# A change to a kernel

A Trainium2 kernel in raw Bass. Each change is traced through the code before it is run; then its result is given, and at the end why.

## The inputs

From the reference program:

~~~python
D_MODEL = 2048
BATCH = 1
SEQ = 512
DEPTH = 1
D_MIX = D_MODEL
W_POOL = D_MIX // 4
W_CONV = D_MIX // 4
W_DSA = D_MIX // 4
W_NSA = D_MIX - W_POOL - W_CONV - W_DSA
HEAD_DIM = 128
POOL_WINDOWS = (2, 4, 8, 16)
N_POOL_GROUPS = len(POOL_WINDOWS)
POOL_GROUP = W_POOL // N_POOL_GROUPS
CONV_WIDTH = 31
DSA_HEADS = W_DSA // HEAD_DIM
IDX_HEADS = 8
IDX_DIM = 64
DSA_TOPK_MAX = 256
NSA_HEADS = W_NSA // HEAD_DIM
NSA_CMP_BLOCK = 32
NSA_CMP_STRIDE = 16
NSA_SEL_BLOCK = 64
NSA_SEL_TOPK = 16
NSA_WINDOW = 512
Q_BLOCK = 128
D_FF = ((8 * D_MODEL + 3 * 256 - 1) // (3 * 256)) * 256
DN_ALPHA = (2 * DEPTH) ** 0.25
DN_BETA = (8 * DEPTH) ** -0.25
ATTN_SCALE = HEAD_DIM ** -0.5
IDX_SCALE = (IDX_HEADS * IDX_DIM) ** -0.5
IN_SIZES = (
    W_POOL,
    W_CONV, W_CONV,
    W_DSA, HEAD_DIM, HEAD_DIM,
    IDX_HEADS * IDX_DIM, IDX_DIM, IDX_HEADS,
    W_NSA,
    HEAD_DIM, HEAD_DIM,
    HEAD_DIM, HEAD_DIM,
    HEAD_DIM, HEAD_DIM,
    NSA_HEADS * 3,
)
def setup_inputs(seed: int = 0) -> dict:
    key = jax.random.key(seed)
    ks = jax.random.split(key, 24)
    L = DEPTH
    def nrm(k, shape, scale):
        return jax.random.normal(k, shape, jnp.float32) * scale
    return {
        'x': nrm(ks[0], (BATCH, SEQ, D_MODEL), 1.0),
        'w_in': nrm(ks[1], (L, D_MODEL, D_IN), D_MODEL ** -0.5),
        'w_out': nrm(ks[2], (L, D_MIX, D_MODEL), D_MIX ** -0.5 * DN_BETA),
        'pool_w': nrm(ks[3], (L, N_POOL_GROUPS, POOL_GROUP, POOL_GROUP), POOL_GROUP ** -0.5),
        'pool_scale': 1.0 + nrm(ks[4], (L, W_POOL), 0.1),
        'conv_w': nrm(ks[5], (L, CONV_WIDTH, W_CONV), CONV_WIDTH ** -0.5),
        'conv_b': nrm(ks[6], (L, W_CONV), 0.02),
        'conv_ln_g': 1.0 + nrm(ks[7], (L, W_CONV), 0.05),
        'conv_ln_b': nrm(ks[8], (L, W_CONV), 0.02),
        'conv_pw_w': nrm(ks[9], (L, W_CONV, W_CONV), W_CONV ** -0.5),
        'conv_pw_b': nrm(ks[10], (L, W_CONV), 0.02),
        'cmp_pos_k': nrm(ks[11], (L, NSA_CMP_BLOCK, HEAD_DIM), 0.1),
        'cmp_pos_v': nrm(ks[12], (L, NSA_CMP_BLOCK, HEAD_DIM), 0.1),
        'cmp_k_w1': nrm(ks[13], (L, NSA_CMP_BLOCK * HEAD_DIM, HEAD_DIM), (NSA_CMP_BLOCK * HEAD_DIM) ** -0.5),
        'cmp_k_w2': nrm(ks[14], (L, HEAD_DIM, HEAD_DIM), HEAD_DIM ** -0.5),
        'cmp_v_w1': nrm(ks[15], (L, NSA_CMP_BLOCK * HEAD_DIM, HEAD_DIM), (NSA_CMP_BLOCK * HEAD_DIM) ** -0.5),
        'cmp_v_w2': nrm(ks[16], (L, HEAD_DIM, HEAD_DIM), HEAD_DIM ** -0.5),
        'ln1_g': 1.0 + nrm(ks[17], (L, D_MODEL), 0.05),
        'ln1_b': nrm(ks[18], (L, D_MODEL), 0.02),
        'ln2_g': 1.0 + nrm(ks[19], (L, D_MODEL), 0.05),
        'ln2_b': nrm(ks[20], (L, D_MODEL), 0.02),
        'w_gate_up': nrm(ks[21], (L, D_MODEL, 2 * D_FF), D_MODEL ** -0.5),
        'w_down': nrm(ks[22], (L, D_FF, D_MODEL), D_FF ** -0.5 * DN_BETA),
    }
def setup_inputs(seed=0):
    import zlib
    import numpy as np
    out = dict(_drawn_inputs(seed))
    spreads = {}
    factors = {'conv_b': 8.0,
     'conv_ln_g': 6.256,
     'conv_ln_b': 24.303,
     'conv_pw_b': 8.0,
     'cmp_pos_k': 8.0,
     'cmp_pos_v': 7.445,
     'cmp_k_w1': 4.116,
     'cmp_k_w2': 4.119,
     'ln1_b': 2.731,
     'ln2_b': 2.875,
     'pool_scale': 3.813}
    for name, (base, spread) in spreads.items():
        noise = np.random.default_rng([zlib.crc32(name.encode()), seed]).standard_normal(out[name].shape)
        drawn = base * np.exp(spread * noise) if base else spread * noise
        out[name] = jnp.asarray(drawn.astype(out[name].dtype))
    for name, factor in factors.items():
        out[name] = (out[name] * factor).astype(out[name].dtype)
    return out
~~~

## The kernel

This version passes the check below. Parts that the changes do not touch are left out, as marked.

~~~python
from collections import namedtuple
from contextlib import ExitStack
import numpy as np
import concourse.bass as bass
from concourse import mybir
F32 = mybir.dt.float32
F32R = mybir.dt.float32r
ALU = mybir.AluOpType
ACT = mybir.ActivationFunctionType
AX = mybir.AxisListType
P = 128
SEQ = 512
D_MODEL = 2048
KT = D_MODEL // P
TT = SEQ // P
D_FF = 5632
HEADS = 4
IDX_HEADS, IDX_DIM = 8, 64
TOPK = min(256, SEQ // 4)
CONV_WIDTH = 31
CMP_BLOCK, CMP_STRIDE = 32, 16
N_CMP = (SEQ - CMP_BLOCK) // CMP_STRIDE + 1
N_COL = N_CMP + 1
COL_TILES = P // N_COL
ALPHA = 2.0 ** 0.25
LN_EPS = 1e-5
ATTN_SCALE = float(P) ** -0.5
IDX_SCALE = float(IDX_HEADS * IDX_DIM) ** -0.5
SLOPES_DSA = [2.0 ** -(2 * h + 1) for h in range(HEADS)]
SLOPES_NSA = [2.0 ** -(2 * h + 2) for h in range(HEADS)]
MASKED = -1e30
PICKED = -3e38
SLAB = 2048
C_POOL, C_A, C_G, C_DQ, C_IQ, C_IK, C_NQ, C_NG = 0, 512, 1024, 1536, 2304, 2816, 2888, 4168
W_IKW, W_NG = IDX_DIM + IDX_HEADS, 3 * HEADS
W_PARTS = ((0, 0, 4), (1, 0, 4), (0, 4, 8), (1, 4, 8), (0, 8, KT), (1, 8, KT))
X_PARTS = ((0, 2), (2, 4), (4, 8), (8, 12), (12, KT))
FIRST_LOADS = (("w", 0), ("x", 0), ("w", 1), ("x", 1), ("w", 2), ("w", 3), ("x", 2), ("w", 4), ("w", 5), ("x", 3), ("x", 4))
N_IDX, N_IKWG, N_CONV, N_POOL, N_QKV = 0, 4, 5, 13, 17
N_IN = 33
N_OUT = 16
FF_CHUNKS = D_FF // P
FF_GROUPS = FF_CHUNKS // 4
S_IQ, S_IKWG, S_CONV, S_SPARE, S_POOL, S_DQ, S_DK, S_DV, S_NQ = 0, 4, 5, 9, 10, 14, 18, 19, 20
S_CK, S_CV, S_SK, S_SV, S_WK, S_WV = 24, 25, 26, 27, 28, 29
N_SLOTS = 30
CONV_OUT = [S_SPARE, S_CONV, S_CONV + 1, S_CONV + 2]
CONV_BANKS = [2, 3, 4, 5]
VEC_ROWS = CONV_WIDTH + 5
V_CB, V_LG, V_LB, V_PB, V_PS = range(CONV_WIDTH, VEC_ROWS)
UNITS = [(S_DQ + h, S_DK, S_DV, SLOPES_DSA[h]) for h in range(HEADS)]
for _h in range(HEADS):
    UNITS += [(S_NQ + _h, S_SK, S_SV, SLOPES_NSA[_h]), (S_NQ + _h, S_WK, S_WV, SLOPES_NSA[_h])]
N_UNITS = len(UNITS)
N_TILES = N_UNITS * TT
SLAB_OF = {S_POOL + g: N_POOL + g for g in range(4)}
SLAB_OF.update({S_DQ + s: N_QKV + s for s in range(16)})
T_SLOTS = [S_IQ, S_IQ + 1, S_IQ + 2, S_IQ + 3, S_IKWG, S_CONV + 3, S_CONV, S_CONV + 1]
RING = len(T_SLOTS)
EARLY = 6
TURN_LAG = EARLY
WEIGH_LAG = TURN_LAG + 2
OUT_LAG = WEIGH_LAG + 1
LO_LAG = OUT_LAG + 1
X1_BANKS = [0, 1, 2, 3, 4, 5, 0, 1, 2, 3, 6, 7, 0, 1, 2, 3]
PE_BLOCKS = 2
SEL_OFF = [None, 0, 2 * P, 5 * P]
MIX_ORDER = [0, 1, 4, 5, 6, 7, 2, 3] + list(range(8, 16))
# ... lines 69 to 74 stand in the diff
PIECES = 7
LOWS = 12
Unit = namedtuple("Unit", "u q par m k")
def ff_units():
    kinds = []
    for g in range(FF_GROUPS - 1):
        kinds += [(4 * g, None), (4 * g + 1, None), (4 * g + 2, None), (None, 2 * g), (None, 2 * g + 1), (4 * g + 3, None)]
    kinds += [(FF_CHUNKS - 4, None), (FF_CHUNKS - 3, None)]
    return [Unit(u, PIECES * u, u % 2, m, k) for u, (m, k) in enumerate(kinds)]
FF_UNITS = ff_units()
TAIL_Q = PIECES * len(FF_UNITS)
N_DOWN = 2 * (FF_GROUPS - 1)
def low_count(m, part):
    last = m // 4 == FF_GROUPS - 1
    first = {"a12": 5, "a22": 6, "s21": 7, "s4": 8}[part]
    return LOWS * (m // 4) + first + (m % 4) * (2 if last else 4)
def head_of(u):
    return u if u < HEADS else HEADS + (u - HEADS) // 2
def closes_head(u):
    return u < HEADS or (u - HEADS) % 2 == 1
def build(nc, x, x_t, w_in, w_out, pool_w, pool_scale, conv_w, conv_b, conv_ln_g, conv_ln_b, conv_pw_w,
          conv_pw_b, cmp_pos_k, cmp_pos_v, cmp_k_w1, cmp_k_w2, cmp_v_w1, cmp_v_w2, ln1_g, ln1_b,
          ln2_g, ln2_b, w_gate_up, w_down, out):
    with ExitStack() as ctx:
        def sb(name, shape, dt=F32, where=ctx):
            return where.enter_context(nc.sbuf_tensor(name, shape, dt))
        def sem(name):
            return ctx.enter_context(nc.semaphore(name))
        psum = ctx.enter_context(nc.psum_tensor("psum", [P, 8, SEQ], F32))
        eps = sb("eps", [P, 1])
        std = sb("std", [P, TT])
        w_room = sb("w_room", [P, 4 * SLAB + P + SHIFT], F32R)
        w_hi, w_lo = (w_room[:, SHIFT + at:SHIFT + at + 2 * SLAB].rearrange("p (s n) -> p s n", s=2)
                      for at in (0, 2 * SLAB + P))
        act = sb("act", [P, 2, KT, SEQ], F32R)
        act_hi, act_lo = act[:, 0, :, :], act[:, 1, :, :]
        raw = sb("raw", [P, 2, SLAB])
        between = sb("between", [P, P - SHIFT])
        mixing = ExitStack()
        with mixing:
            def sbm(name, shape):
                return sb(name, shape, F32, mixing)
            proj = sbm("proj", [P, N_SLOTS, SEQ])
            dist = sbm("dist", [P, SEQ])
            sel = sbm("sel", [P, 9 * P])
            pt = sbm("pt", [P, 2, 13 * P])
            blk = sbm("blk", [P, 2, CMP_BLOCK * CMP_BLOCK])
            cmp_p = sbm("cmp_p", [P, 16 * N_COL])
            vecs = sbm("vecs", [P, 4, VEC_ROWS])
            pos = sbm("pos", [P, 2 * CMP_BLOCK])
            iwg = sbm("iwg", [P, TT, W_IKW + W_NG])
            cmp_dist = sbm("cmp_dist", [P, TT * N_COL])
            cmp_kT = sbm("cmp_kT", [P, N_COL])
            cmp_h = sbm("cmp_h", [P, 2, N_COL])
            cmp_v = sbm("cmp_v", [P, P])
            ident_sum = sbm("ident_sum", [P, N_COL])
            w2 = sbm("w2", [P, 2, P])
            inv_count = sbm("inv_count", [P, 16])
            top8 = sbm("top8", [P, 8])
            row_max = sbm("row_max", [P, RING])
            neg_max = sbm("neg_max", [P, RING])
            row_sum = sbm("row_sum", [P, RING])
            row_inv = sbm("row_inv", [P, RING])
            cmp_m = sbm("cmp_m", [P, 16])
            cmp_r = sbm("cmp_r", [P, 16])
            v1_room = sbm("v1_room", [P, SLAB])
            ident = sbm("ident", [P, P])
        feed = ExitStack()
        feed_ctx = ctx.enter_context(feed)
        acc_scope = ExitStack()
        with acc_scope:
            acc = sb("acc", [P, TT, D_MODEL], F32, acc_scope)
        nat = sb("nat", [P, 2, SEQ], F32, feed)
        hs4 = sb("hs4", [P, 2, 2, HALF_TOKS], F32R, feed)
        hs21 = sb("hs21", [P, 2, 2, SEQ], F32R, feed)
        stage = sb("stage", [P, 4, 2, SEQ], F32, feed)
        raw_c = sb("raw_c", [P, 2, GRAN], F32, feed)
        temps = sb("temps", [P, 4, HALF_TOKS], F32, feed)
        a12_scope = ExitStack()
        with a12_scope:
            a12 = sb("a12", [P, KT // 2, HALF_TOKS], F32, a12_scope)
        h01 = sb("h01", [P, 2, 2, SEQ], F32R, feed)
        a11_scope = ExitStack()
        with a11_scope:
            a11 = sb("a11", [P, KT // 2, HALF_TOKS], F32, a11_scope)
        h23 = sb("h23", [P, 2, 2, SEQ], F32R, feed)
        a2_scope = ExitStack()
        with a2_scope:
            below_s1 = sb("below_s1", [P, SHIFT], F32, a2_scope)
            s1 = sb("s1", [P, KT // 2, HALF_TOKS], F32, a2_scope)
            below_a2 = sb("below_a2", [P, SLAB], F32, a2_scope)
            a21 = sb("a21", [P, KT // 2, HALF_TOKS], F32, a2_scope)
            a22 = sb("a22", [P, KT // 2, HALF_TOKS], F32, a2_scope)
        x_room = sb("x_room", [P, 4 * SLAB + SHIFT], F32R, feed)
        xs_1, xs_2 = (x_room[:, SHIFT + at:SHIFT + at + 2 * SLAB].rearrange("p (a k n) -> p a k n", a=2, n=HALF_TOKS)
                      for at in (0, 2 * SLAB))
        first_norm = ExitStack()
        with first_norm:
            ln1_gain = sb("ln1_gain", [P, D_MODEL], F32, first_norm)
            ln1_bias = sb("ln1_bias", [P, D_MODEL], F32, first_norm)
        s4_scope = ExitStack()
        with s4_scope:
            xs_4 = sb("xs_4", [P, 2, KT // 2, HALF_TOKS], F32R, s4_scope)
        ln2_gain = sb("ln2_gain", [P, D_MODEL], F32, feed)
        ln2_bias = sb("ln2_bias", [P, D_MODEL], F32, feed)
        tail_sums = sb("tail_sums", [P, TT - 1, 4], F32, feed)
        minus_mean = sb("minus_mean", [P, TT - 1], F32, feed)
        square_sum = sb("square_sum", [P, TT - 1], F32, feed)
        gains, biases = (ln1_gain, ln2_gain), (ln1_bias, ln2_bias)
        x_raw = proj[:, 0:KT, :]
        vec_nat = sel[0:VEC_ROWS, 0:SEQ]
        pos_nat = sel[0:2 * CMP_BLOCK, SEQ:SEQ + P]
        later = cmp_p[:, 0:P]
        ones = cmp_p[:, P:2 * P]
        ik_high = blk[64:128, 0, 0:SEQ]
        relu_ring = pt[:, :, :].rearrange("p a b -> p (a b)")[:, 0:6 * SEQ].rearrange("p (r s) -> p r s", r=6)
        squares = relu_ring
        rstd_conv = proj[:, S_CONV + 3, :]
        tmp_a, tmp_b = blk[:, 0, 0:SEQ], blk[:, 0, SEQ:2 * SEQ]
        cmp_pre = proj[:, S_IKWG, 0:2 * P]
        cmp_pT = blk[:, 0, 0:SEQ]
        spare_1, spare_2 = ((x_room[:, at:at + SLAB], x_room[:, at + SLAB:at + 2 * SLAB])
                            for at in (SHIFT, SHIFT + 2 * SLAB))
        spare_4 = tuple(xs_4[:, a, :, :].rearrange("p k n -> p (k n)") for a in range(2))
        late = [(x_room[:, at:at + GRAN], x_room[:, at + GRAN:at + 2 * GRAN]) for at in range(0, 8 * GRAN, 2 * GRAN)]
        raw_slot = [raw[:, i // 2, (i % 2) * GRAN:(i % 2 + 1) * GRAN] for i in range(4)] + \
            [raw_c[:, i, :] for i in range(2)]
        def ring_hi(at):
            r = at % 4
            return w_room[:, r * GRAN:r * GRAN + GRAN]
        def ring_lo(at):
            r = at % 4
            return w_room[:, P + (4 + r) * GRAN:P + (4 + r) * GRAN + GRAN]
        def block_pair(room):
            flat = room[:, :, :, :].rearrange("p a j n -> p (a j n)")
            return tuple(flat[:, at:at + GRAN].rearrange("p (a j n) -> p a j n", a=2, j=2) for at in (0, GRAN))
        h11, hs3 = block_pair(h01)
        h12, h22 = block_pair(h23)
        x11, x12, x21, x22 = (stage[:, at, :, :] for at in range(4))
        hs2, hs1 = hs21[:, :, :, 0:HALF_TOKS], hs21[:, :, :, HALF_TOKS:SEQ]
        def h_tile(k, part, i):
# ... lines 216 to 221 stand in the diff
                     "s3": act_lo[:, 0:kh, HALF_TOKS:SEQ]}
        s_source = {"s1": s1, "s2": a22, "s4": a12, "s3": a11}
        s_temp, p5_temp, p16_temp, p167_temp = (temps[:, i, :] for i in range(4))
        g2_room = [psum[:, bank, HALF_TOKS:SEQ] for bank in (1, 6)]
        rstd_diagonal, ones_row = temps[:, 1, 0:P], temps[0:1, 1, P:2 * P]
        feed_ident, small = temps[:, 0, 0:P], temps[:, 0, P:2 * P]
        stats = small[:, 0:TT * 24].rearrange("p (i n s) -> p i n s", i=TT, n=4)
        moments = small[:, TT * 24:TT * 26].rearrange("p (i s) -> p i s", i=TT)
        rstd, shift = small[:, TT * 26:TT * 27], small[:, TT * 27:TT * 28]
        silu_g = temps[:, 2:4, :].rearrange("p a n -> p (a n)")
        r1 = [psum[:, 4 + i, 0:HALF_TOKS] for i in range(2)]
        r2, r3 = psum[:, 6, 0:HALF_TOKS], psum[:, 7, 0:HALF_TOKS]
        d1, d2, d3 = psum[:, 2:4, :], psum[:, 0:2, :], psum[:, 5:8:2, :]
        pt_flat = pt[:, :, :].rearrange("p a b -> p (a b)")
        aux_weights = {"v0": proj[:, S_IQ:S_IQ + 4, :].rearrange("p k s -> p (k s)"), "v1": v1_room[:, :],
                       "pool": pt_flat[:, 0:SEQ], "pw": pt_flat[:, SEQ:SEQ + SLAB]}
        raw_loaded = [sem(f"raw_loaded{i}") for i in range(2)]
        aux_loaded = {name: sem(f"aux_loaded_{name}") for name in aux_weights}
        aux_used = sem("aux_used")
        split_begun = sem("split_begun")
        hi_done = sem("hi_done")
        split_done = sem("split_done")
        slab_done = sem("slab_done")
        x_loaded = [sem(f"x_loaded{i}") for i in range(len(X_PARTS))]
        small_loaded = sem("small_loaded")
        const_ready = sem("const_ready")
        ident_ready = sem("ident_ready")
        xt_hi = sem("xt_hi")
        xt_lo = sem("xt_lo")
        bank_free = [sem(f"bank_free{i}") for i in range(2)]
        vec_t = sem("vec_t")
        vec_ready = sem("vec_ready")
        iwg_t = sem("iwg_t")
        iwg_ready = sem("iwg_ready")
        gates_ready = sem("gates_ready")
        ik_dup = sem("ik_dup")
        logit_done = sem("logit_done")
        relu_done = sem("relu_done")
        relu_used = sem("relu_used")
        dve = sem("dve")
        conv_out = sem("conv_out")
        channel_sum = sem("channel_sum")
        mean_done = sem("mean_done")
        centred = sem("centred")
        squared = sem("squared")
        var_done = sem("var_done")
        std_ready = sem("std_ready")
        normed = sem("normed")
        silu_ready = sem("silu_ready")
        pw_done = sem("pw_done")
        pool_in = sem("pool_in")
        pool_done = sem("pool_done")
        v_t = sem("v_t")
        v_nat = sem("v_nat")
        blk_ready = sem("blk_ready")
        cmp_pre_ready = sem("cmp_pre_ready")
        cmp_pre_t = sem("cmp_pre_t")
        gelu_ready = sem("gelu_ready")
        cmp2_done = sem("cmp2_done")
        cmp_kv = sem("cmp_kv")
        cmp_logit = sem("cmp_logit")
        cmp_shift = sem("cmp_shift")
        cmp_exp = sem("cmp_exp")
        cmp_prob = sem("cmp_prob")
        cmp_t = sem("cmp_t")
        cmp_t_ready = sem("cmp_t_ready")
        qk_done = sem("qk_done")
        scored = sem("scored")
        max_ready = sem("max_ready")
        exp_done = sem("exp_done")
        inv_ready = sem("inv_ready")
        prob_ready = sem("prob_ready")
        tr_done = sem("tr_done")
        pt_ready = sem("pt_ready")
        pv_done = sem("pv_done")
        mix_hi = sem("mix_hi")
        mix_split = sem("mix_split")
        part_loaded = [sem(f"part_loaded{i}") for i in range(len(W_PARTS))]
        part_hi = sem("part_hi")
        part_lo = sem("part_lo")
# ... lines 302 to 320 left out
        s_natural = sem("s_natural")
        s_high = sem("s_high")
# ... lines 323 to 325 left out
        lo_ready = sem("lo_ready")
# ... lines 327 to 382 left out
        def _(sp):
# ... lines 384 to 406 left out
            for n in (2, 3):
                sp.wait_ge(part_lo, n + 3)
                load(n % 2, win[:, :, C_IQ + n * P:C_IQ + (n + 1) * P], KT)
            sp.wait_ge(split_done, N_IKWG - 1)
            ikwg = raw[:, 0, 0:KT * (W_IKW + W_NG)].rearrange("p (k n) -> p k n", k=KT)
            nc.sync.dma_start(ikwg[:, :, 0:W_IKW], win[:, :, C_IK:C_IK + W_IKW]).then_inc(raw_loaded[0], 16)
            nc.sync.dma_start(ikwg[:, :, W_IKW:], win[:, :, C_NG:C_NG + W_NG]).then_inc(raw_loaded[0], 16)
            with sp.Fori(0, 4) as c:
                sp.wait_ge(split_done, 2 * c + (N_CONV - 1))
                load(1, win[:, :, bass.ds(c * P + C_G, P)], KT)
                sp.wait_ge(split_done, 2 * c + N_CONV)
                load(0, win[:, :, bass.ds(c * P + C_A, P)], KT)
            def pairs(count, first, column):
                with sp.Fori(0, count) as c:
                    sp.wait_ge(split_done, 2 * c + (first - 1))
                    load(1, win[:, :, bass.ds(c * (2 * P) + column, P)], KT)
                    sp.wait_ge(split_done, 2 * c + first)
                    load(0, win[:, :, bass.ds(c * (2 * P) + (column + P), P)], KT)
# ... lines 425 to 454 left out
            def gate_up(first, chunk):
                for u in range(2):
                    sp.wait_ge(split_done, first + (u - 1))
                    load((u + 1) % 2, wgu[:, :, bass.ds(chunk * P + u * D_FF, P)], KT)
# ... lines 459 to 474 left out
            def load_b11(un):
                load_block(un, 2 + un.par, 0, 0)
            def load_b12(un):
                load_block(un, un.par, 0, 1)
# ... lines 479 to 482 left out
            def released(un, e):
                sp.wait_ge(lo_ready, un.q + e + 1)
# ... lines 485 to 519 left out
            sp.wait_ge(lo_ready, TAIL_Q + 1)
            load_down(0, last, 6)
            sp.wait_ge(lo_ready, TAIL_Q + 2)
# ... lines 523 to 538 left out
        def _(pool):
# ... lines 540 to 585 left out
            split(0, 48, N_IKWG, KT * (W_IKW + W_NG))
# ... lines 587 to 665 left out
        def _(pe):
# ... lines 667 to 671 left out
            for _ in range(24):
                nc.tensor.transpose(psum[:, 7, 0:P], ident[:, :], ident[:, :])
            def feature_slab(bank, slot, ready, m=P):
                pe.wait_ge(split_done, ready)
                for k in range(KT):
                    cols = slice(k * m, (k + 1) * m)
                    mm = passes(psum[0:m, bank, :], w_hi[:, slot, cols], w_lo[:, slot, cols],
                                act_hi[:, k, :], act_lo[:, k, :], k == 0, k == KT - 1)
# ... lines 680 to 691 left out
            def part_slab(n, ks, done):
                pe.wait_ge(part_lo, done)
                for k in ks:
# ... lines 695 to 697 left out
                    mm = passes(psum[:, n % 2, :], w_hi[:, n % 2, cols], w_lo[:, n % 2, cols],
                                act_hi[:, k, :], act_lo[:, k, :], k == 0, k == KT - 1)
                if ks[-1] == KT - 1:
# ... lines 701 to 706 left out
            part_slab(2, range(kh, KT), 8)
# ... lines 708 to 786 left out
            def scores(g):
                q, k, _, _ = UNITS[g // TT]
# ... lines 789 to 860 left out
            def out_tile(n, part, i, slab, last=None):
                toks, out_ap = slice(i * P, (i + 1) * P), psum[:, 4 * (n % 2) + i, :]
                w_h, w_l = slab
                for k in range(4):
                    t, cols = 4 * part + k, slice(k * SEQ, (k + 1) * SEQ)
                    first_mm, last_mm = t == 0, (part == 3 if last is None else last) and k == 3
                    nc.tensor.matmul(out_ap, act_hi[:, t, toks], w_h[:, cols], start=first_mm, stop=False)
                    nc.tensor.matmul(out_ap, act_lo[:, t, toks], w_h[:, cols], start=False, stop=False)
                    mm = nc.tensor.matmul(out_ap, act_hi[:, t, toks], w_l[:, cols], start=False, stop=last_mm)
# ... lines 870 to 902 left out
                        if i == TT - 1:
                            mm.then_inc(slab_done, 1)
                        elif part == 3:
                            mm.then_inc(tile_done, 1)
            pe.wait_ge(split_done, FF0 - 3)
            for i in range(TT):
                pe.wait_ge(tile_added, TILES0 + 4 + i + 1)
                mm = out_tile(3, 0, i, ring(FF0 - 4))
            mm.then_inc(slab_done, 1)
            def turn_x1(i):
                pe.wait_ge(x1_ready[i], 1)
                pe.wait_ge(ident_ready, 2)
                for q in range(4):
                    e = 4 * i + q
                    if e in (10, 11):
                        pe.wait_ge(tile_added, TILES0 + 12 + (e - 8) + 1)
                    elif e >= 6:
                        pe.wait_ge(x1_lo, e - 5)
                    elif e >= 4:
                        pe.wait_ge(tile_added, TILES0 + 12 + (e - 4) + 1)
                    for k in range(4):
                        mm = nc.tensor.transpose(psum[:, X1_BANKS[e], k * P:(k + 1) * P],
                                                 acc[:, i, (4 * q + k) * P:(4 * q + k + 1) * P], feed_ident)
                    mm.then_inc(x1_t, 1)
            for i in range(TT):
                if i >= 2:
                    turn_x1(i - 2)
                parts = [(1, spare_2), (2, spare_1), (3, ring(FF0 - 3))]
                if i == TT - 1:
                    parts = parts[2:] + parts[:2]
                for e, (part, slab) in enumerate(parts):
                    if i == 0:
                        pe.wait_ge(split_done, FF0 - 3 + part)
                    mm = out_tile(3, part, i, slab, last=e == 2)
                    if i == TT - 1:
                        mm.then_inc(slab_done, 1)
                    elif e == 2:
                        mm.then_inc(tile_done, 1)
            for half in range(2):
                pe.wait_ge(x1_lo, 8 * half + 8)
                toks = slice(half * half_toks, (half + 1) * half_toks)
                for v in range(2):
                    u = v if half == 0 else 1 - v
                    pe.wait_ge(split_done, FF0 + 1 + u)
                    for k in range(KT):
                        cols = slice(k * P, (k + 1) * P)
                        mm = passes(psum[:, 4 + u, toks], w_hi[:, 1 - u, cols], w_lo[:, 1 - u, cols],
                                    act_hi[:, k, toks], act_lo[:, k, toks], k == 0, k == KT - 1)
                        if half == 0 and (v, k) in ((0, 1), (1, KT // 2 - 1)):
                            turn_x1(2 + v)
                    if half == 1:
                        mm.then_inc(slab_done, 1)
            pe.wait_ge(x1_kept, 4 * TT)
            for u in range(2):
                pe.wait_ge(split_done, FF0 + 3 + u)
                slab_hi, slab_lo = spare_4 if u == 0 else (w_hi[:, 1, :], w_lo[:, 1, :])
                for k in range(KT):
                    cols = slice(k * P, (k + 1) * P)
                    mm = passes(psum[:, 6 + u, :], slab_hi[:, cols], slab_lo[:, cols],
                                act_hi[:, k, :], act_lo[:, k, :], k == 0, k == KT - 1)
                mm.then_inc(slab_done, 1)
            pe.wait_ge(hid_ready, 1)
            for b in range(2):
                nc.tensor.matmul(psum[:, b, :], act_hi[:, KT // 2, 0:P], act_hi[:, KT // 2, :], start=True, stop=True)
            early, after = slice(0, HALF_TOKS), slice(HALF_TOKS, SEQ)
            def product(un, e, out_ap, mov_hi, mov_lo, opens):
                pe.wait_ge(lo_ready, un.q + e + 1)
                stat_hi, stat_lo = ring_hi(un.q + e), ring_lo(un.q + e)
                for k in range(kh):
                    cols = slice(k * P, (k + 1) * P)
                    nc.tensor.matmul(out_ap, stat_hi[:, cols], mov_hi[:, k, :], start=opens and k == 0, stop=False,
                                     skip_group_check=not opens)
                    nc.tensor.matmul(out_ap, stat_hi[:, cols], mov_lo[:, k, :], start=False, stop=False,
                                     skip_group_check=not opens)
                    mm = nc.tensor.matmul(out_ap, stat_lo[:, cols], mov_hi[:, k, :], start=False, stop=k == kh - 1,
                                          skip_group_check=not opens)
                mm.then_inc(gran_done, 1)
            def chunk(un):
                m, par, first = un.m, un.par, un.m == 0
                if m >= 2:
# ... lines 983 to 988 stand in the diff
                    pe.wait_ge(s_low, 2)
                product(un, 1, r3, s_hi["s1"], s_lo_part["s1"], True)
                pe.wait_ge(p1_seeded, m + 1)
                if first:
                    pe.wait_ge(s_low, 4)
                product(un, 2, r2, s_hi["s2"], s_lo_part["s2"], False)
                pe.wait_ge(p5_copied, m + 1)
                if first:
                    pe.wait_ge(s_low, 6)
                product(un, 3, r3, s_hi["s4"], s_lo_part["s4"], False)
                pe.wait_ge(p16_copied, m + 1)
                if first:
                    pe.wait_ge(s_low, 8)
                product(un, 4, r2, s_hi["s3"], s_lo_part["s3"], False)
                product(un, 5, r1[par], act_hi[:, kh:KT, early], act_lo[:, kh:KT, early], False)
                pe.wait_ge(p167_copied, m + 1)
                product(un, 6, r2, act_hi[:, kh:KT, after], act_lo[:, kh:KT, after], False)
            def down_product(un, e, out_ap, room, opens):
                pe.wait_ge(lo_ready, un.q + e + 1)
                w_h, w_l = ring_hi(un.q + e), ring_lo(un.q + e)
                for i in range(2):
                    toks = slice(i * P, (i + 1) * P)
                    for j in range(2):
                        cols = slice(j * SEQ, (j + 1) * SEQ)
                        nc.tensor.matmul(out_ap[:, i, :], room[:, 0, j, toks], w_h[:, cols], start=opens and j == 0,
                                         stop=False, skip_group_check=not opens)
                        nc.tensor.matmul(out_ap[:, i, :], room[:, 1, j, toks], w_h[:, cols], start=False, stop=False,
                                         skip_group_check=not opens)
                        mm = nc.tensor.matmul(out_ap[:, i, :], room[:, 0, j, toks], w_l[:, cols], start=False,
                                              stop=j == 1, skip_group_check=not opens)
                mm.then_inc(gran_done, 1)
            def down(un):
                k, g = un.k, un.k // 2
                if k % 2 == 0:
                    pe.wait_ge(hid_lo, LOWS * (g + 1))
                if k > 0:
                    pe.wait_ge(x11_copied, k)
                down_product(un, 0, d1, h11, True)
                if k % 2 == 0:
                    pe.wait_ge(c12_done, 4 * g + 4)
                    pe.wait_ge(c11_done, 4 * g + 2)
                else:
                    pe.wait_ge(x12_added, k)
                down_product(un, 1, d3, hs1, True)
                pe.wait_ge(down_seeded, k + 1)
                down_product(un, 2, d2, hs2, False)
                pe.wait_ge(x22_copied, k + 1)
                down_product(un, 3, d3, hs4, False)
                pe.wait_ge(x12_copied, k + 1)
                down_product(un, 4, d2, hs3, False)
                down_product(un, 5, d1, h12, False)
                pe.wait_ge(x22_added, k + 1)
                down_product(un, 6, d2, h22, False)
            def down_products(i, k, stat, w_h, w_l, col):
                cols, out_ap = slice(col * SEQ, (col + 1) * SEQ), psum[:, stat, :]
                nc.tensor.matmul(out_ap, h_tile(k, 0, i), w_h[:, cols], start=k == 0, stop=False)
                nc.tensor.matmul(out_ap, h_tile(k, 1, i), w_h[:, cols], start=False, stop=False)
                return nc.tensor.matmul(out_ap, h_tile(k, 0, i), w_l[:, cols], start=False, stop=k == 3)
            for un in FF_UNITS:
                if un.k is None:
                    chunk(un)
                else:
                    down(un)
            added = TILES0 + 16
            hid_last = LOWS * (FF_GROUPS - 1) + 8
            for e in range(16):
                i, n = e // 4, e % 4
                if e < 2:
                    pe.wait_ge(x21_copied, N_DOWN)
                elif e < 4:
                    pe.wait_ge(x11_copied, N_DOWN)
                elif e >= 8:
                    pe.wait_ge(tile_added, added + e - 8 + 1)
                elif e == 4:
                    pe.wait_ge(c11_done, FF_CHUNKS - 2)
                    pe.wait_ge(g2_ready, FF_CHUNKS - 2)
                    pe.wait_ge(c12_done, FF_CHUNKS - 1)
                    pe.wait_ge(h2_ready, FF_CHUNKS - 2)
                for k in range(4):
                    piece = 2 * n + k // 2
# ... lines 1069 to 1072 left out
                    if i == 0 and piece < 4:
                        pe.wait_ge(lo_ready, TAIL_Q + piece + 1)
                    elif i == 0:
                        pe.wait_ge(late_low, piece - 3)
                    w_h, w_l = late[piece - 4] if piece >= 4 else (ring_hi(TAIL_Q + piece), ring_lo(TAIL_Q + piece))
# ... lines 1078 to 1085 left out
            for _ in range(24):
# ... lines 1087 to 1093 left out
        def _(act):
# ... lines 1095 to 1097 left out
            for kind, j in FIRST_LOADS:
# ... lines 1099 to 1101 left out
                else:
                    act.wait_ge(x_loaded[j], 16)
                    for k in range(*X_PARTS[j]):
                        nc.scalar.copy(act_hi[:, k, :], x_raw[:, k, :]).then_inc(xt_hi, 1)
# ... lines 1106 to 1108 left out
            part_high(2, kh, KT)
# ... lines 1110 to 1169 left out
            def mix_high(m):
                chunk, product = MIX_ORDER[m], psum[:, MIX_BANKS[m], :]
                if chunk < 4:
                    act.wait_ge(pool_done, chunk + 1)
                    nc.scalar.activation(act_hi[:, chunk, :], product, ACT.Copy,
                                         scale=vecs[:, chunk, V_PS:V_PS + 1]).then_inc(mix_hi, 1)
                else:
                    act.wait_ge(pw_done, chunk - 3)
                    nc.scalar.activation(act_hi[:, chunk, :], product, ACT.Identity,
# ... lines 1179 to 1214 left out
            def head_out(u):
                if closes_head(u):
                    o = head_of(u)
                    act.wait_ge(pv_done, u + 1)
                    nc.scalar.copy(act_hi[:, MIX_ORDER[8 + o], :], psum[:, 6 + o % 2, :]).then_inc(mix_hi, 1)
# ... lines 1220 to 1230 left out
            def x1_high(i):
                for q in range(4):
                    e = 4 * i + q
                    act.wait_ge(x1_t, e + 1)
                    nc.scalar.copy(act_hi[:, 4 * q:4 * q + 4, i * P:(i + 1) * P],
# ... lines 1236 to 1267 left out
            def high(at, src):
                nc.scalar.copy(ring_hi(at), src).then_inc(hi_ready, 1)
            def unit_high(un, e):
                if e == 0:
                    act.wait_ge(block_loaded[2 + un.par], 16 * (un.u // 2 + 1))
# ... lines 1273 to 1282 left out
                high(un.q + e, raw_slot[(2 + un.par, 2 + un.par, 2 + un.par, 4, un.par, 5, 2 + un.par)[e]])
# ... lines 1284 to 1300 left out
            def chunk(un):
                m, par, g = un.m, un.par, un.m // 4
# ... lines 1303 to 1309 left out
                nc.scalar.copy(r2, r1[par]).then_inc(p1_seeded, 1)
# ... lines 1311 to 1314 left out
                elif m > 0:
                    act.wait_ge(h2_ready, m)
                    part_high(h11, prev, nat[:, prev, 0:HALF_TOKS])
# ... lines 1318 to 1328 left out
                elif kind == 3 and g == FF_GROUPS - 2 or kind == 0 and last:
                    part_high(hs3, prev, nat[:, prev, HALF_TOKS:SEQ])
# ... lines 1331 to 1349 left out
                nc.scalar.activation(p5_temp, r1[par], ACT.Silu).then_inc(c11_done, 1)
# ... lines 1351 to 1406 left out
            part_high(h11, 0, nat[:, 0, 0:HALF_TOKS])
# ... lines 1408 to 1414 left out
            part_high(h11, 1, nat[:, 1, 0:HALF_TOKS])
# ... lines 1416 to 1426 left out
            for i in range(TT - 1):
                for n in range(4):
                    act.wait_ge(tile_added, added + 4 * i + n + 1)
                    nc.scalar.activation(act_hi[:, n, :], acc[:, i, n * SEQ:(n + 1) * SEQ], ACT.Copy,
# ... lines 1431 to 1435 left out
                nc.scalar.activation(act_hi[:, 0:4, :].rearrange("p k s -> p (k s)"), acc[:, i, :], ACT.Square,
# ... lines 1437 to 1448 left out
        def _(ve):
# ... lines 1450 to 1459 left out
            for kind, j in FIRST_LOADS:
                if kind == "w":
                    part_low(*W_PARTS[j], j + 1)
                else:
                    for k in range(*X_PARTS[j]):
                        ve.wait_ge(xt_hi, k + 1)
                        nc.vector.tensor_tensor(act_lo[:, k, :], x_raw[:, k, :], act_hi[:, k, :].bitcast(F32),
                                                ALU.subtract).then_inc(xt_lo, 1)
            part_low(2, 0, kh, 7)
            part_low(2, kh, KT, 8)
# ... lines 1470 to 1493 left out
            for i in range(1, TT):
# ... lines 1495 to 1511 left out
                for _ in range(TOPK // 8):
# ... lines 1513 to 1588 left out
            def mix_lo(m, bank, **affine):
                lo, hi = act_lo[:, MIX_ORDER[m], :], act_hi[:, MIX_ORDER[m], :].bitcast(F32)
# ... lines 1591 to 1714 left out
            def x1_split(i):
                for q in range(4):
# ... lines 1717 to 1722 left out
                    nc.vector.tensor_tensor(act_lo[here],
                                            psum[:, X1_BANKS[e], :].rearrange("p (k s) -> p k s", k=4),
                                            act_hi[here].bitcast(F32), ALU.subtract).then_inc(x1_lo, 1)
# ... lines 1726 to 1751 left out
            def low(q, hi, lo, src):
                ve.wait_ge(hi_ready, q + 1)
                nc.vector.tensor_tensor(lo, src, hi.bitcast(F32), ALU.subtract).then_inc(lo_ready, 1)
            def unit_low(un, e):
                b11, b12, b22, b21 = raw_slot[2 + un.par], raw_slot[un.par], raw_slot[4], raw_slot[5]
                low(un.q + e, ring_hi(un.q + e), ring_lo(un.q + e), (b11, b11, b11, b22, b12, b21, b11)[e])
                if e == 0:
                    ve.wait_ge(block_loaded[un.par], 16 * (un.u // 2 + 1))
# ... lines 1760 to 1767 left out
            def tail_low(d):
                hi, lo = ring_hi(TAIL_Q + d), ring_lo(TAIL_Q + d)
                ve.wait_ge(hi_ready, TAIL_Q + 2 * d + 1)
                nc.vector.tensor_tensor(lo, raw_slot[TAIL_SLOTS[d][0]], hi.bitcast(F32), ALU.subtract)\
                    .then_inc(lo_ready, 1)
# ... lines 1773 to 1780 left out
            def third_sum(j):
                nc.vector.tensor_tensor(s_temp, nat[:, j, 0:HALF_TOKS], nat[:, j, HALF_TOKS:SEQ], ALU.subtract)\
# ... lines 1783 to 1788 left out
            def chunk(un):
# ... lines 1790 to 1797 left out
                nat_e, nat_a = nat[:, prev, 0:HALF_TOKS], nat[:, prev, HALF_TOKS:SEQ]
# ... lines 1799 to 1829 left out
                h1 = p16_temp if kind < 2 else nat[:, j, 0:HALF_TOKS]
                nc.vector.tensor_tensor(h1, p16_temp, p5_temp, ALU.mult).then_inc(h1_ready, 1)
                following(un, 2)
                if kind < 2:
                    ve.wait_ge(h1_ready, m + 1)
                    if not last:
                        link(nc.vector.tensor_tensor(s_temp, p16_temp, nat[:, j, 0:HALF_TOKS], ALU.add))
# ... lines 1837 to 1840 left out
                h2 = p167_temp if kind < 2 else nat[:, j, HALF_TOKS:SEQ]
# ... lines 1842 to 1871 left out
            part_low(h11, 0, nat[:, 0, 0:HALF_TOKS], 1)
# ... lines 1873 to 1885 left out
            part_low(h11, 1, nat[:, 1, 0:HALF_TOKS], 3)
# ... lines 1887 to 1935 left out
def kernel(**inputs):
# ... lines 1937 to 1940 left out
    by_feature = inputs["x"][0].T.reshape(KT, P, SEQ).transpose(1, 0, 2)
# ... lines 1942 to 1950 left out
~~~

## The check

Each version is built for the chip and then run in the instruction-level simulator with its race detector on. The run must end, and the outputs must be finite and agree with the reference within bounds. A version can fail by a data race, a semaphore race, a deadlock, NaN or inf, wrong values, a read of memory that it has not written, or a refusal by the build. The simulator fills memory that was never written with NaN and refuses most reads of bytes that still belong to an earlier tile.

## Change 1, to the kernel above

~~~diff
--- before.py
+++ after.py
@@ -69,6 +69,7 @@
 MIX_BANKS = [4, 5, 6, 7, 4, 5, 6, 7]
 GRAN = SLAB // 2
 SHIFT = 16
+TURN_IN = 4
 HALF_TOKS = SEQ // 2
 S_ORDER = ("s1", "s2", "s4", "s3")
 TAIL_SLOTS = ((0, 32), (2, 32), (4, 63), (5, 63), (1, 32), (3, 32), (0, 33), (2, 33))
@@ -216,6 +217,7 @@
             room = ((h11, h12), (hs3, h22))[i // 2][k // 2]
             return room[:, part, k % 2, (i % 2) * P:(i % 2 + 1) * P]
         kh = KT // 2
+        near_act = act_hi[:, 0:2, :].rearrange("p k s -> p (k s)")[:, SEQ - SHIFT // 2:SEQ - SHIFT // 2 + HALF_TOKS]
         s_hi = {"s1": xs_1[:, 1, :, :], "s2": xs_2[:, 0, :, :], "s4": xs_4[:, 0, :, :],
                 "s3": act_hi[:, 0:kh, HALF_TOKS:SEQ]}
         s_lo_part = {"s1": xs_1[:, 0, :, :], "s2": xs_2[:, 1, :, :], "s4": xs_4[:, 1, :, :],
@@ -983,6 +985,10 @@
                     pe.wait_ge(c11_done, m - 1)
                 if m % 4 == 3:
                     pe.wait_ge(x12_added, 2 * (m // 4) + 2)
+                if m % 4 == 0:
+                    pe.wait_ge(lo_ready, un.q + 1)
+                    for _ in range(TURN_IN):
+                        nc.tensor.matmul(r1[par], ring_hi(un.q)[:, 0:P], near_act, start=True, stop=True)
                 product(un, 0, r1[par], act_hi[:, 0:kh, early], act_lo[:, 0:kh, early], True)
                 pe.wait_ge(c12_done, m + 1)
                 if first:
~~~

### Trace

1. The diff, hunk by hunk.
 - Hunk 1 adds the constant `TURN_IN = 4`.
 - Hunk 2 adds the view `near_act`, flat columns 504 to 759 of `act_hi[:, 0:2, :]`.
 - Hunk 3, in PE `chunk(un)` when `m % 4 == 0`, waits `lo_ready >= un.q + 1`. It then issues four matmuls into `r1[par]` with stationary `ring_hi(un.q)[:, 0:P]` and moving `near_act`. No semaphore is incremented.

2. Shapes and legality. `SHIFT // 2` is 8, so the slice starts at 512 - 8 = 504 and holds 256 columns, inside 1024. The k and s dimensions are adjacent, so it is one step-1 run. The stationary is 128 x 128 and the output is 128 x 256 fp32, which is 1 KiB in one bank. Both operands are F32R in SBUF, like those of `product`. Nothing here gives the build a reason to refuse.

3. The stationary operand. Are its bytes ready? For m=0, `un.q = 0`: `ring_hi(0)` is `w_room[:, 0:1024]`, and `lo_ready >= 1` follows `low`, which itself waits `hi_ready >= 1`. For m=4, u=6 and q=42: ring slot 2, wait 43. For m=40, ten groups of six units precede it, u=60 and q=420: slot 0, wait 421. The `gran_done` that lets a slot go is attached to the last matmul of `product(un, 0, ...)`, behind the new reads. PE matmuls complete in program order, so the slot stays held.

4. The PSUM target. `r1[par]` is bank 4 or 5, columns 0 to 255. Could a reader still want the old data, or share the bank? The new matmuls stand after `c11_done >= m - 1` and, at odd positions, the `x12_added` wait. They also take the same `lo_ready` wait that `product(un, 0, ...)` already took before opening the bank. For m=4 the wait is `c11_done >= 3`, as before. No access to the bank is reached earlier than before. Each new matmul has `start=True`, and so does product 0 at k=0, which clears the bits and overwrites; the Trainium skill's PSUM page states that effect of `first_mm`. The extra values do not survive.

5. The moving operand, split by its rows. Flat 504 to 511 is `act_hi[:, 0, 504:512]`; flat 512 to 759 is `act_hi[:, 1, 0:248]`. The second piece is in the early half, which product 0 reads anyway. The first piece lies in tokens 256 to 511 of row k=0. With kh=8, `s_hi["s3"]` is `act_hi[:, 0:kh, HALF_TOKS:SEQ]`, so those eight columns belong to s3.

6. When do those columns change? The gate-up slabs before the feed read `act_hi[:, k, :]` over all 512 tokens, so they then hold turned x1. Later they must hold s3, whose source is `a11`. At m=0 PE guards the s operands in steps: `s_low` 2 before s1, 4 before s2, 6 before s4, 8 before `product(un, 4, r2, s_hi["s3"], ...)`. Before this change nothing on PE touched the s3 columns between the last gate-up slab and that wait for 8. The warming pair after `hid_ready` reads row `KT // 2` = 8, outside 0:kh.

7. Does `lo_ready >= 1` cover the s3 high write? It proves the first ring granule was copied high and subtracted. It would also order s3's writer only if that engine had finished s3 before `hi_ready` reached 1, or had been waited for elsewhere. The lines placing the s writes against `high(0, ...)` are left out. The stepped waits to 8 have a purpose only if s work is still going on after granule 0 is ready; a finished s3 would make them redundant. s3 can also be written only after the last full gate-up slab has read its bytes, and it is last in `S_ORDER`. So at m=0 the four matmuls read columns 504 to 511 while s3's high half may be written there.

8. Could the overlap be harmless to ordering because the product is discarded? The values are discarded, yet the read of SBUF remains a read against a write with no wait between them. Wrong output does not follow, only the race.

9. Later trips. By m=4, PE itself has waited for `s_low >= 8`, so s3 is settled and the reads at m = 4, 8, ..., 40 are clean. The tail rewrites `act_hi[:, 0:4, :]` only after `tile_added` counts that depend on later PE work. The added wait meets the same increment that product 0 needs next, so no new cycle arises.

10. Weighing. Operand legality, the stationary read, the bank and deadlock close. The read of eight s3 columns in the first chunk, ahead of `s_low >= 8`, has no printed ordering with their rewrite. The forecast is a data race at m=0; the remaining doubt is the omitted order of the s3 high copies and granule 0.

Verdict before the run: it fails with a data race (chance of passing: 17 in 100).

### Result

The version failed with a data race.

~~~text
RaceCondition: Single-core race (core 0)
WRITE(act) without proper synchronization with prior op READ(act) which is PE instruction #3112, but this WRITE is only synchronized with PE instructions through #3106.
Prior Instruction I-4198 :  PE Matmult out=[dt.float32@psum_set+2048:[[4096, 128], [1, 256]]] in=[dt.float32r@act_set+504:[[16384, 128], [1, 256]], dt.float32r@w_room_set:[[8336, 128], [1, 128]]] start_tensor_calc=True stop_tensor_calc=True tile_size=(128, 128) tile_position=(0, 0) 
Current Instruction I-14628 : ACT TensorCopy wait:S[s_natural]>=8 out=[dt.float32r@act_set+256:[[16384, 128], [512, 4], [1, 256]]] in=[dt.float32@a11_set:[[2048, 128], [1, 1024]]]  update:S[s_high]++1
~~~

## Trying a fix

Steps 5 to 7 found it: the READ at act_set+504 is `near_act`, whose first eight columns lie in the block that the WRITE at act_set+256 fills from `a11`, waiting `s_natural` >= 8. PE #3112 is the READ; that WRITE is synchronized only through #3106.

~~~diff
--- before.py
+++ after.py
@@ -218,5 +218,5 @@
             return room[:, part, k % 2, (i % 2) * P:(i % 2 + 1) * P]
         kh = KT // 2
-        near_act = act_hi[:, 0:2, :].rearrange("p k s -> p (k s)")[:, SEQ - SHIFT // 2:SEQ - SHIFT // 2 + HALF_TOKS]
+        near_act = act_hi[:, 0, 0:HALF_TOKS]
         s_hi = {"s1": xs_1[:, 1, :, :], "s2": xs_2[:, 0, :, :], "s4": xs_4[:, 0, :, :],
                 "s3": act_hi[:, 0:kh, HALF_TOKS:SEQ]}
~~~

The view now ends at column 255, and the s3 copy starts at column 256, so they share no byte. `product(un, 0, ...)` reads exactly these 256 columns after the same `lo_ready` wait, so their writers are already ordered. Shape, PSUM target, group flags and semaphore counts stay as they were. The remaining risk is a fault at the bank or stationary operand which the first stop hid; steps 3 and 4 make that unlikely. Chance of passing: 94 in 100.

The patched version passed the check.

The run confirms that the patched version passes; it was not run on a chip. The patch cures the fault: no byte is shared and no order is added. It gives up the offset start and the stretch over two rows; row 1, columns 0 to 255, would do as well. In the forecast, "reads exactly these 256 columns" holds for k=0 of `product(un, 0, ...)`, which reads rows 0 to 7.

## Why change 1 failed

The rule, from the message: a write must be ordered after an earlier read of the same bytes, even when the value read is discarded. Before the change, PE's printed code after the last gate-up slab read the s3 columns only behind `s_low` at 8, so the copy needed no order against a read this late.

On a chip the result would survive: a read cannot spoil the copy, and by the Trainium skill's PSUM page the opening matmul of `product(un, 0, ...)`, with start set, overwrites the same 256 columns of `r1[par]`. Not run there.

The trace in hindsight. The trace's forecast was right, by the right cause; steps 5 to 7 decided it. Step 4 is false in one place: "at odd positions, the x12_added wait". The code has it only at `m % 4 == 3`, so the added block, at `m % 4 == 0`, never takes it. Step 7 rested on left-out lines, guessing from the stepped `s_low` waits that s work was still going on after granule 0. The message settles that doubt: the `a11` copy is not ordered after the added read. Step 8's view that wrong output does not follow stands. The patched version bears the cause out, since moving the view alone was enough.

To carry over. When filler matmuls with a discarded result are added, check every byte of both operands, a few columns across a half boundary included, against the next writer of those bytes and the PE work that writer has waited for.
